# A change to a kernel

A Trainium2 kernel in raw Bass. Each change is traced through the code before it is run; then its result is given, and at the end why.

## The inputs

From the reference program:

~~~python
D_MODEL = 1024
BATCH = 1
SEQ = 256
DEPTH = 1
GRID_W = 64
CTX_LEN = 256
CHUNK = 64
GLA_HEADS = 4
GLA_DK = 64
GLA_DV = 128
GLA_GATE_RANK = 16
GLA_GATE_TAU = 16.0
RET_HEADS = 4
RET_DK = 128
RET_DV = 128
RET_GAMMA_EXP0 = 5
ROPE_BASE = 10000.0
N_EXPERTS = 16
EC_CAPACITY_FACTOR = 2
EXPERT_FF = 1408
N_ADA = 6
EPS = 1e-6
GLA_QK = GLA_HEADS * GLA_DK
GLA_V = GLA_HEADS * GLA_DV
RET_QK = RET_HEADS * RET_DK
RET_V = RET_HEADS * RET_DV
MIX_WIDTH = GLA_V + RET_V
IN_WIDTHS = (GLA_QK, GLA_QK, GLA_V, 2 * GLA_GATE_RANK, GLA_V, RET_QK, RET_QK, RET_V, RET_V)
IN_WIDTH = sum(IN_WIDTHS)
IN_SPLIT_POINTS = tuple(int(p) for p in np.cumsum(IN_WIDTHS)[:-1])
F32 = jnp.float32
DEPTH_2 = 2
D_MIX = D_MODEL
N_MIXERS = 4
GROUP_W = D_MIX // N_MIXERS
N_PARTS = 10
D_IN = N_PARTS * GROUP_W
CONV_A_K = 31
DIFF_HEADS = 4
DIFF_DQK = GROUP_W // (2 * DIFF_HEADS)
DIFF_DV = 2 * DIFF_DQK
ROPE_HALF = DIFF_DQK // 2
Q_BLOCK = 128
CHUNK_2 = 128
SG_GROUPS = 4
CONV_D_K = 3
def setup_inputs(seed=0):
    out = dict(first_inputs(seed))
    for name, value in second_inputs(seed + 1).items():
        if name != "x":
            out[name + "_2"] = value
    return out
def setup_inputs(seed=0):
    import zlib
    import numpy as np
    out = dict(_drawn_inputs(seed))
    spreads = {}
    factors = {'norm1_w': 4.676,
     'gla_gate_b': 5.121,
     'gla_norm_w': 8.0,
     'ret_norm_w': 7.799,
     'norm2_w': 5.976,
     'conv_a_b_2': 8.0,
     'ln_a_g_2': 7.263,
     'ln_a_b_2': 64.0,
     'lam_q1_2': 4.025,
     'lam_k1_2': 5.82,
     'lam_q2_2': 8.0,
     'lam_k2_2': 8.0,
     'subln_g_2': 7.027,
     'sg_ln_g_2': 7.622,
     'sg_ln_b_2': 64.0,
     'sg_b_2': 7.55,
     'norm2_g_2': 3.54}
    for name, (base, spread) in spreads.items():
        noise = np.random.default_rng([zlib.crc32(name.encode()), seed]).standard_normal(out[name].shape)
        drawn = base * np.exp(spread * noise) if base else spread * noise
        out[name] = jnp.asarray(drawn.astype(out[name].dtype))
    for name, factor in factors.items():
        out[name] = (out[name] * factor).astype(out[name].dtype)
    return out
~~~

## The kernel

This version passes the check below. Parts that the changes do not touch are left out, as marked.

~~~python
from contextlib import ExitStack
import numpy as np
import concourse.bass as bass
from concourse import mybir
F32 = mybir.dt.float32
F32R = mybir.dt.float32r
ACT = mybir.ActivationFunctionType
ALU = mybir.AluOpType
AX = mybir.AxisListType
P = 128
T = 256
N2 = 2 * T
D = 1024
KT = D // P
# ... lines 15 to 28 left out
SLOT = 4096
# ... lines 30 to 32 left out
def offsets(parts, base=0):
    out, at = {}, base
    for name, size in parts:
        out[name] = (at, size)
        at += size
# ... lines 38 to 44 stand in the diff
V2_PARTS = [("caw", 62), ("cab", 2), ("lag", 2), ("lab", 2), ("cdw", 6), ("subg", 1), ("sglng", GW),
            ("sglnb", GW), ("sgb", 2 * P), ("lam", 4 * DQ)]
C0_AT, C0_N = offsets(C0_PARTS)
C1_AT, C1_N = offsets(C1_PARTS)
C2_AT, C2_N = offsets(C2_PARTS)
V0_AT, V0_N = offsets(V0_PARTS)
V2_AT, V2_N = offsets(V2_PARTS)
def shape_constants():
    f = np.float32
    p = np.arange(P)
    j, i = p[:, None], p[None, :]
    same = (j // CH) == (i // CH)
    c0 = {"ident": np.eye(P), "ones": np.ones((P, P)),
          "sel2": (p[:, None] % 32 == np.arange(8)[None, :]),
          "slot1": (p[:, None] % CAP) + 1, "iota32": np.broadcast_to(np.arange(CAP) + 1, (P, CAP)),
          "incl": j <= i}
    tok = np.arange(T)
    pos = np.stack([tok // 64, tok % 64]).astype(f)
# ... lines 63 to 72 stand in the diff
    msk = np.stack([ii >= jj, jj >= ii], 1)
    qpos = np.broadcast_to(np.stack([tok + 1, T - tok]), (P, 2, T))
    t2 = np.arange(2)[None, :] * P + p[:, None]
    kpos = np.broadcast_to(np.stack([T - 1 - t2, t2], 2)[..., None], (P, 2, 2, 4))
    pc, ic = (p % CH)[:, None], np.arange(CH)[None, :]
    c1 = {"prefI": (j <= i) & same, "sufI": (j >= i) & same,
# ... lines 79 to 85 stand in the diff
    ang2 = (inv2[d % 8][:, None] * np.where((d < 16)[:, None], pos[0][None], pos[1][None])).astype(f)
    rot2 = np.zeros((P, P))
    for m in range(P):
# ... lines 89 to 92 left out
    c2 = {"cos2": np.cos(ang2), "sin2": np.sin(ang2), "rot2": rot2, "ones64": (j // 64) == (i // 64)}
    def pack(parts, c):
        return np.ascontiguousarray(np.concatenate(
            [np.asarray(c[n]).astype(f).reshape(P, size) for n, size in parts], 1))
    return pack(C0_PARTS, c0), pack(C1_PARTS, c1), pack(C2_PARTS, c2)
def build(nc, ap, out):
    with ExitStack() as ctx:
        TOTAL = 53003
        big = ctx.enter_context(nc.sbuf_tensor("big", [P, TOTAL], F32))
        PB = [ctx.enter_context(nc.psum_tensor(f"bank{i}", [P, 512], F32))[:, :] for i in range(8)]
        BIG_AT = nc.sbuf_base - 4 * TOTAL
        sems = {}
        def S(name):
# ... lines 106 to 112 stand in the diff
        KV_AT = PERS - 4 * N2
        ARENA1 = 3 * SLOT
        ARENA2 = NSLOT * SLOT
# ... lines 116 to 129 left out
        resid = pers_view("resid", KT, N2)
# ... lines 131 to 143 left out
        def c0(name, *dims):
            return view(PERS + names2["c0"][0] + C0_AT[name][0], *dims)
        def c1(name, *dims):
            return view(PERS + names2["cR"][0] + C1_AT[name][0], *dims)
        def c2(name, *dims):
            return view(PERS + names2["cR"][0] + C2_AT[name][0], *dims)
        def v0(name, *dims):
            return view(PERS + names2["v0"][0] + V0_AT[name][0], *dims)
        SW_AT = names2["cR"][0] + C2_N
# ... lines 153 to 159 stand in the diff
            return view(s * SLOT, *dims)
        B1, b1_end = offsets([
            ("gq", 512), ("gk", 512), ("gktm", 1024), ("gv", 2048), ("gz", 512), ("rktm", 1024),
            ("rv", 2048), ("sgg", 1024), ("srg", 1024), ("la", 2048), ("rq", 1024), ("rk", 1024),
            ("kw", 1024), ("kwr", 2048), ("Sg", 2048), ("Sr", 1024), ("ke", 1024), ("EA", 1024),
            ("wgz", 256), ("gw", 512), ("lg", 16), ("wk", 16)], ARENA1)
        assert b1_end <= PERS, (b1_end, PERS)
# ... lines 167 to 170 left out
        gz = b1("gz", N2)
        part = view(PERS - 3 * 512, 3, 512)
        sgg, srg = b1("sgg", 4, T), b1("srg", 4, T)
# ... lines 174 to 183 left out
        gw = b1("gw", 512)
        lg = b1("lg", 2, 8)
        wk = b1("wk", 2, 8)
        H_AT = PERS + names2["h"][0]
# ... lines 188 to 248 left out
        assert b4_end <= KV_AT, (b4_end, KV_AT)
# ... lines 250 to 262 left out
        assert B4["WT"][0] + 1024 == B4["E"][0] + 1024 + KT * 256
# ... lines 264 to 267 left out
        mix = h
        def weights_to(u):
            if u % 4 < 2:
# ... lines 271 to 277 stand in the diff
        assert bc_end <= KV_AT
        def cc(name, *dims):
            return view(BC[name][0], *dims)
        c_x = resid[:, :, T:N2]
# ... lines 282 to 296 left out
        def c_evicted(n):
            own = C_TILES[n][0]
            return S("c_out_" + own), sum(t[0] == own for t in C_TILES[:n + 1])
# ... lines 300 to 319 left out
        def parts32r(name, off, *dims):
            n = int(np.prod(dims))
            a = nc.alloc_sbuf_tensor_at(name, [P, n], F32R, offset=BIG_AT + 4 * off)[:, :]
            return a.rearrange("p (a b) -> p a b", a=dims[0]) if len(dims) == 2 else a
# ... lines 324 to 328 left out
        h_lo = [parts32r(f"h_lo{k}", H_AT + k * N2, N2) for k in range(KT)]
# ... lines 330 to 335 left out
        h1_hi = [parts32r(f"h1_hi{c}", ARENA2 + SLOT + (8 + 4 * c) * T, 4, T) for c in range(2)]
        assert ARENA2 + SLOT + 16 * T <= PERS and H_AT % 8 == 0
        RAW = 260
        RAW_HI, RAW_LO = KV_AT - 184, ARENA2 + SLOT + 16 * T
        assert RAW_HI >= b4_end and RAW_HI + KT * RAW <= PERS and RAW_HI % 8 == 0
        assert RAW_LO + KT * RAW <= RAW_HI and RAW_LO % 8 == 0
        r_hi, r_lo = (parts32r(name, at, KT, RAW) for name, at in (("raw_hi", RAW_HI), ("raw_lo", RAW_LO)))
# ... lines 343 to 354 left out
        hh1 = [parts32r(f"hh1_{k}", 2 * SLOT + k * N2, N2) for k in range(KT)]
        W1_AT = B1["kw"][0]
# ... lines 357 to 364 stand in the diff
            return slot(g % 2, KT, 512)[:, 4 * (u % 2):4 * (u % 2) + 4, p * 256:(p + 1) * 256]
        def unit1(t, u):
# ... lines 367 to 403 left out
        def bc(a, axis, shape):
            return a.unsqueeze(axis).to_broadcast(shape)
        def proj1_pairs():
            s = float(P) ** -0.5
            def fm(dst, m, func=None):
                return (P, T, None, m % 2 * P, "A", dst[:, m, :], func)
            def tm(dst, p):
                return [(P, 512, 2 * x, 0, "D", dst[:, 2 * x:2 * x + 2, p * 256:(p + 1) * 256], None)
                        for x in range(2)]
            out = [[fm(gq, m, 0.125) for m in range(2)],
                   tm(gktm, 0)]
            out += [tm(gv, 0) + [(P, T, "turned", m, "A", gk[:, m, :], None) for m in range(2)], tm(gv, 1)]
            out += [[(P, 512, 2, 0, "A", rktm[:, 0:2, p * 256:(p + 1) * 256], s)]
                    + [fm(rk, 2 * p + m, s) for m in range(2)] for p in range(2)]
            out += [[fm(rq, 2 * p + m) for m in range(2)] for p in range(2)]
            out += [tm(rv, p) for p in range(2)]
            for dst in (sgg, srg):
                out += [[fm(dst, 2 * p + m, "silu") for m in range(2)] for p in range(2)]
            return out
        def proj1_tiles():
            pairs = proj1_pairs()
            return [[(None,) * 5 + (t[4],) for t in pairs[2 * g] + pairs[2 * g + 1]] for g in range(7)]
# ... lines 426 to 431 stand in the diff
            def add(self, owner):
                self.owner.append(owner)
                return len(self.owner) - 1
            def emptied(self, n):
                o = self.owner[n]
                return S("tile_out_" + o), sum(1 for x in self.owner[:n + 1] if x == o)
# ... lines 438 to 489 left out
        ADA_FIRST, ADA_MIX, ADA_LATE = 4, 13, 22
# ... lines 491 to 511 left out
        def _(sp):
# ... lines 513 to 520 left out
            sp.dma_start(big[:, PERS + names2["c0"][0]:PERS + names2["c0"][0] + C0_N], ap["c0"]).then_inc(S("first_in"), 16)
            sp.dma_start(big[:, PERS + names2["v0"][0]:PERS + names2["v0"][0] + V0_N], ap["v0"]).then_inc(S("first_in"), 16)
            sp.dma_start(resid[:, :, 0:T], ap["xT"]).then_inc(S("tokens_in"), 16)
            sp.dma_start(resid[:, :, T:N2], ap["ctxT"]).then_inc(S("tokens_in"), 16)
# ... lines 525 to 533 left out
            def ada_own(i):
                sp.wait_ge(S("ada_ps"), ada_last(i, ada_place))
# ... lines 536 to 573 left out
            sp.wait_ge(S("ada_ps"), ADA_LATE)
# ... lines 575 to 581 left out
            sp.wait_ge(S("ada_ps"), 24)
# ... lines 583 to 638 left out
            for q in range(4):
                sp.wait_ge(S("final"), 2 * q + 2)
                sp.dma_start(out[:, 2 * q:2 * q + 2, :], resid[:, 2 * q:2 * q + 2, 0:T]).then_inc(S("stored"), 16)
            sp.wait_ge(S("stored"), 64)
        @block.gpsimd
# ... lines 644 to 652 stand in the diff
            at = PERS + names2["cR"][0]
            pool.dma_start(big[:, at:at + C2_N], ap["c2"]).then_inc(S("second_in"), 16)
            pool.dma_start(big[:, at + C2_N:at + C2_N + 1024], ap["sgw"]).then_inc(S("second_in"), 16)
            at = PERS + V2_BASE
            pool.dma_start(big[:, at:at + 2 * V2_N], ap["v2"]).then_inc(S("second_in"), 16)
            for n in range(4):
                pool.wait_ge(S("htm_out"), n + 1)
                tt_, kh = n % 2, n // 2
                for x in range(2):
                    i_ = nc.gpsimd.tensor_tensor(htm_lo[tt_ * 4 + 2 * kh + x], htm_full[:, tt_, kh, x * T:(x + 1) * T],
                                                 htm_hi[:, tt_, kh * 512 + x * T:kh * 512 + (x + 1) * T].bitcast(F32), ALU.subtract)
                i_.then_inc(S("htm_lo"), 1)
            pool.wait_ge(S("ada_ps"), 23)
            for v in range(28 + 64):
# ... lines 667 to 670 left out
                elif v < 28:
# ... lines 672 to 677 left out
        def _(pe):
            used = [0] * NSLOT
            tiles = Tiles()
# ... lines 681 to 683 left out
            def mm(o, l, r, start=True, stop=True):
                return nc.tensor.matmul(o, l, r, start=start, stop=stop)
# ... lines 686 to 689 left out
            def ada_rows(i):
# ... lines 691 to 706 left out
                m.then_inc(S("ada_ps"), 1)
                if i == last - 1:
                    ada_open.append(ada_batch(i))
            def ada_columns():
                while ada_open:
# ... lines 712 to 716 left out
                    if first in (4, 12):
                        pe.wait_ge(S("mod_out"), 4 + first // 12)
# ... lines 719 to 774 left out
            def split_product(o, st, mv, first, last):
                mm(o, st[0], mv[0], first, False)
                mm(o, st[1], mv[0], False, False)
                return mm(o, st[0], mv[1], False, last)
# ... lines 779 to 789 left out
            first = proj1_pairs()[0]
            for _, _, _, _, owner, _, _ in first:
                tiles.add(owner)
            for k in range(KT):
# ... lines 794 to 803 left out
                for x, (_, N, _, col, _, _, _) in enumerate(first):
                    m = split_product(PB[x][:, 0:N], tuple(v[:, col:col + P] for v in w),
                                      (hh1[k][:, 0:N], h_lo[k][:, 0:N]), k == 0, k == KT - 1)
                    if k == KT - 1:
# ... lines 808 to 823 stand in the diff
                    if p == 0:
                        continue
                    t = tiles.add(owner)
                    bank_free(t)
                    if tt == "turned":
                        pe.wait_ge(*tiles.emptied(len(proj1_pairs()[0])))
# ... lines 830 to 835 left out
                    for y in range(1 if tt is None else 2):
                        for k in range(KT):
                            w = first_parts(p, k)
                            if tt is None:
                                m = split_product(PB[t % 4][:, 0:N], tuple(v[:, col:col + P] for v in w),
                                                  (hh1[k][:, 0:N], h_lo[k][:, 0:N]), k == 0, k == KT - 1)
                            else:
                                c_ = slice((tt + y) * P, (tt + y + 1) * P)
# ... lines 844 to 851 stand in the diff
                        pe.wait_ge(*tiles.emptied(q))
                        pe.wait_ge(S("ada_part"), 5)
# ... lines 854 to 877 stand in the diff
                    mm(PB[4][:, 0:256], c1("sufC", P), c0t[:, 0:256], True, False)
                    mm(PB[4][:, 0:256], ones, c1t[:, 0:256], False, True)
                    mm(PB[4][:, 256:512], c1("prefC", P), c0t[:, 256:512]).then_inc(S("decay_ps"), 1)
                    mm(PB[5][:, 0:256], c1("sufC", P), c1t[:, 0:256])
                    mm(PB[5][:, 256:512], ones, c0t[:, 256:512], True, False)
                    mm(PB[5][:, 256:512], c1("prefC", P), c1t[:, 256:512], False, True).then_inc(S("decay_ps"), 1)
                    for tt in range(2):
                        mm(PB[6 + tt][:, 0:256], c1("sufS", P), la[:, tt, 0:256])
                        mm(PB[6 + tt][:, 256:512], c1("prefS", P), la[:, tt, 256:512]).then_inc(S("decay_ps"), 1)
            for x in ("A", "D"):
                pe.wait_ge(S("tile_out_" + x), tiles.owner.count(x))
            ada_step(13)
            for d in range(2):
                pe.wait_ge(S("decay_out"), d + 1)
                for ht in range(2):
                    for tt in range(2):
                        m = mm(PB[4 + d][:, ht * 256 + tt * P:ht * 256 + (tt + 1) * P],
                               la[:, tt, d * 256 + ht * P:d * 256 + (ht + 1) * P],
                               c1("prefI" if d == 0 else "sufI", P))
# ... lines 897 to 976 left out
                m.then_inc(S("hnorm_ps"), 1)
            ada_columns()
# ... lines 979 to 985 stand in the diff
                if hh >= 2:
                    pe.wait_ge(S("ret_step"), hh - 1)
# ... lines 988 to 1047 left out
            pe.wait_ge(S("tile_out_D"), tiles.owner.count("D"))
# ... lines 1049 to 1076 left out
            mm(PB[5][:, E:2 * E], c0("incl", P), mk[:, 1, :], False, True).then_inc(S("router_ps"), 1)
# ... lines 1078 to 1094 left out
            def gather_rest(k):
                pe.wait_ge(S("routed"), 8)
                pe.wait_ge(S("xeT_out"), min(k + 1, 2) if k < 4 else k - 1)
                if k == 3:
                    pe.wait_ge(S("mod_out"), 6)
# ... lines 1100 to 1294 left out
            for layer in range(2):
# ... lines 1296 to 1370 left out
                for g, group in enumerate(proj2_tiles(layer)):
                    if g == 4:
                        pe.wait_ge(S("tile_out_A"), A_TILES_BEFORE[layer] + n_a(proj2_tiles(layer)[:3]))
# ... lines 1374 to 1384 left out
                for x in ("A", "D"):
                    pe.wait_ge(S("tile_out_" + x), tiles.owner.count(x))
# ... lines 1387 to 1457 left out
                pe.wait_ge(*tiles.emptied(OUT2_AT[layer] + 5))
# ... lines 1459 to 1465 left out
                def mlp_pe(i, paired):
# ... lines 1467 to 1485 left out
                    if paired:
                        pe.wait_ge(S("mod_out"), 7 + layer)
# ... lines 1488 to 1509 left out
        def _(act):
# ... lines 1511 to 1513 left out
            def ada_out(*chunks):
                for i in chunks:
# ... lines 1516 to 1518 left out
                    act.wait_ge(S("ada_ps"), i + 1)
# ... lines 1520 to 1541 left out
            A(lg[:, 1, :], v0("rdl", 8), ACT.Abs).then_inc(S("exp_log"), 1)
# ... lines 1543 to 1552 left out
            for t in range(4):
                A(h[:, t, :], resid[:, t, :], ACT.Square).then_inc(S("sq_a"), 1)
# ... lines 1555 to 1557 left out
            def w1_high(u):
                if u % 4 == 0:
                    act.wait_ge(S(f"slot_full{u // 4 % 2}"), 16 * (u // 4 % 2 + u // 8 + 1))
                if u >= NWB:
                    act.wait_ge(S("tile_in"), PAIR_END[(u - NWB) // 2])
                A(unit1(w1_hi, u), unit1_raw(u), ACT.Copy).then_inc(S("w_hi_ready"), 1)
            def first_high(first, s_):
                c_ = slice(s_ * T, (s_ + 1) * T)
                for k in range(first, first + 4):
                    act.wait_ge(S(("h_scaled", "cx_scaled")[s_]), k + 1)
                    A(hh1[k][:, c_], h[:, k, c_], ACT.Identity, bias=modv[:, 0, k, s_:s_ + 1]) \
# ... lines 1569 to 1581 left out
            for p, pair in enumerate(proj1_pairs()):
# ... lines 1583 to 1585 left out
                    for tt in range(4):
                        act.wait_ge(S("gate_ps"), tt + 1)
                        A(la[:, tt, :], PB[(6, 4)[tt % 2]], ACT.Copy).then_inc(S("gate_out"), 1)
# ... lines 1589 to 1595 stand in the diff
                        src = PB[n % 4][0:M, 0:N]
                        if tt not in (None, "turned"):
                            src = src.rearrange("p (t n) -> p t n", n=256)
# ... lines 1599 to 1602 left out
                        i_.then_inc(S("tile_out_A"), 1)
# ... lines 1604 to 1608 left out
                if p == 0:
                    act.wait_ge(S("gate_in"), 32)
                    A(wgz_hi, wgz, ACT.Copy).then_inc(S("wgz_split"), 1)
# ... lines 1612 to 1673 left out
            for mt in range(KT):
                act.wait_ge(S("tile_out_D"), n_d(proj1_tiles()) + 1 + mt + 1)
                A(h[:, mt, 0:T], resid[:, mt, 0:T], ACT.Square).then_inc(S("sq_a"), 1)
# ... lines 1677 to 1791 left out
            for half in range(2):
                act.wait_ge(S("acc_done"), 2 * E - 1 + half)
                for t in range(4 * half, 4 * half + 4):
                    A(h[:, t, 0:T], resid[:, t, 0:T], ACT.Square).then_inc(S("sq_a"), 1)
# ... lines 1796 to 1808 left out
            for layer in range(2):
# ... lines 1810 to 1834 left out
                for group in proj2_tiles(layer):
                    for M, N, tok_major, _, _, owner, dst, func in group:
                        j = n - PROJ2_AT[layer]
                        if owner == "A":
# ... lines 1839 to 1844 left out
                            A(dst, src, FUNC[func], scale=scale, accum_out=total).then_inc(S("tile_out_A"), 1)
# ... lines 1846 to 1848 left out
                        if j == 17:
                            act.wait_ge(S("tile_out_A"), A_TILES_BEFORE[layer] + n_a(proj2_tiles(layer)) - 2)
# ... lines 1851 to 1906 left out
                for q in range(KT):
                    w_high(layer, 20 + q + NWB)
                    act.wait_ge(S("tile_out_D"), D_TILES_AFTER_OUT[layer] - KT + q + 1)
# ... lines 1910 to 1912 left out
                    A(sq_out[:, q, 0:nf], resid[:, q, 0:nf], ACT.Square).then_inc(S("sq_a"), 1)
                    A(r_hi[:, q, 0:nf], resid[:, q, 0:nf], ACT.Copy, scale=asc[:, 3 + 2 * layer, q, 0:1]) \
                        .then_inc(S("h_hi_ready"), 1)
                    if layer == 0:
                        A(h[:, q, T:N2], resid[:, q, T:N2], ACT.Square).then_inc(S("cx_sq"), 1)
# ... lines 1918 to 1925 left out
                def mlp_round(i, last, context=False):
                    for n in range(16):
# ... lines 1928 to 1947 left out
                        if n >= 12 and last:
                            nx = T
                            for dt in (2 * q, 2 * q + 1):
                                act.wait_ge(S("y_out"), 64 * layer + 56 + dt + 1 + 4)
                                A(h[:, dt, 0:nx], resid[:, dt, 0:nx], ACT.Square).then_inc(S("sq_a"), 1)
# ... lines 1953 to 1964 left out
        def _(dve):
# ... lines 1966 to 1969 left out
            def tt(o, a, b, op):
                return V.tensor_tensor(o, a, b, op)
# ... lines 1972 to 2021 left out
            for t in range(4, KT):
                tt(h[:, t, :], resid[:, t, :], resid[:, t, :], ALU.mult).then_inc(S("sq_d"), 1)
            def modulation(cols, steps, bank):
                dve.wait_ge(S("ada_cols"), cols)
                for layer, first, last in steps:
                    tt(modv[:, layer, first:last, :],
                       PB[bank][:, 2 * first:2 * last].rearrange("p (a b) -> p a b", b=2),
                       bc(v0("bada", 3, 48)[:, layer, first:last], 2, [P, last - first, 2]), ALU.add) \
                        .then_inc(S("mod_out"), 1)
                    mods[0] += 1
                dve.wait_ge(S("mod_out"), mods[0])
# ... lines 2033 to 2048 left out
            def first_apply(first, s_):
                c_ = slice(s_ * T, (s_ + 1) * T)
                for k in range(first, first + 5):
                    if k < first + 4:
                        V.scalar_tensor_tensor(h[:, k, c_], resid[:, k, c_], asc[:, 0, k, s_:s_ + 1], rs[:, c_],
                                               ALU.mult, ALU.mult).then_inc(S(("h_scaled", "cx_scaled")[s_]), 1)
                    if k > first:
                        dve.wait_ge(S(("h_hi_ready", "cx_hi")[s_]), k)
                        V.scalar_tensor_tensor(h_lo[k - 1][:, c_], h[:, k - 1, c_], modv[:, 0, k - 1, s_:s_ + 1],
                                               hh1[k - 1][:, c_].bitcast(F32), ALU.add, ALU.subtract) \
# ... lines 2059 to 2067 left out
            first_apply(4, 0)
            w1_low(2)
            w1_low(3)
# ... lines 2071 to 2085 stand in the diff
                    if owner == "D":
                        dve.wait_ge(S("tile_in"), n + 1)
                        V.tensor_copy(dst, PB[n % 4][0:M, 0:N].rearrange("p (t n) -> p t n", n=256)) \
                            .then_inc(S("tile_out_D"), 1)
# ... lines 2090 to 2097 stand in the diff
                if p == 0:
                    dve.wait_ge(S("wgz_split"), 1)
                    tt(wgz_lo, wgz, wgz_hi.bitcast(F32), ALU.subtract).then_inc(S("wgz_split"), 1)
# ... lines 2101 to 2104 left out
                if p == 7:
# ... lines 2106 to 2108 left out
                    V.scalar_tensor_tensor(lg[:, 0, :], v0("rdl", 8), 0.0, lg[:, 1, :], ALU.min, ALU.subtract) \
                        .then_inc(S("la_lg_wk"), 1)
                    dve.wait_ge(S("c1_in"), 32)
                    dve.wait_ge(S("la_lg_wk"), 2)
                    tt(wk, c1("kpos", 2, 8), bc(lg[:, 0, :], 1, [P, 2, 8]), ALU.mult).then_inc(S("la_lg_wk"), 1)
            dve.wait_ge(S("decay_out"), 2)
            for x in range(2):
                i_ = tt(kw[:, x, :].rearrange("p (a b) -> p a b", a=2), kw[:, x, :].rearrange("p (a b) -> p a b", a=2),
                        bc(gktm[:, 2 + x, :], 1, [P, 2, 256]), ALU.mult)
# ... lines 2118 to 2140 left out
            tt(kd, em, bc(gk2, 1, [P, 2, 512]), ALU.mult).then_inc(S("gla_step"), 1)
# ... lines 2142 to 2162 left out
            for hp2 in range(2):
                i_ = tt(prt[:, 4 * hp2:4 * hp2 + 4, :], PB[4 + hp2][:, :].rearrange("p (a b) -> p a b", a=4),
                        bc(c1("cmask", P), 1, [P, 4, P]), ALU.mult)
# ... lines 2166 to 2175 left out
            for x in range(2):
                for d in range(2):
                    i_ = tt(kwr[:, x, d, :].rearrange("p (a b) -> p a b", a=4), rktm[:, x, :].rearrange("p (a b) -> p a b", a=4),
                            bc(wk[:, x, d * 4:d * 4 + 4], 2, [P, 4, P]), ALU.mult)
            i_.then_inc(S("kwr_ready"), 1)
            dve.wait_ge(S("mixer_ps"), 3)
            dve.wait_ge(S("j_out"), 2)
            for hp in range(2):
# ... lines 2184 to 2190 stand in the diff
            def decayed_queries(hh):
                dve.wait_ge(S("dec_in"), RH + hh + 1)
                q2 = rqd[:, hh, :].rearrange("p (a b) -> p a b", a=2)
                tt(q2, q2, bc(rq[:, hh, :], 1, [P, 2, T]), ALU.mult).then_inc(S("dec_ready"), 1)
# ... lines 2195 to 2198 left out
            def head_roots(g):
# ... lines 2200 to 2202 left out
                tt(view(B1["la"][0] + 1024 * g, 8, P), bc(ident, 1, [P, 8, P]), bc(rs[:, x], 2, [P, 8, P]), ALU.mult) \
                    .then_inc(S("hn_step"), 1)
            def head_mix(g, banks):
                o_, w_, dst = ((og, "gnorm", mix_g), (orr, "rnorm", mix_r))[g]
                for hh in range(4):
                    i_ = V.scalar_tensor_tensor(dst[:, hh, :], o_[:, hh, :], v0(w_, 4)[:, hh:hh + 1],
# ... lines 2209 to 2242 left out
            for mt in range(KT):
                dve.wait_ge(S("tile_in"), n + 1)
                V.scalar_tensor_tensor(resid[:, mt, 0:T], out1_bank(mt), modv[:, 0, 16 + mt, 0:1], resid[:, mt, 0:T],
                                       ALU.mult, ALU.add).then_inc(S("tile_out_D"), 1)
# ... lines 2247 to 2255 left out
            tt(aff, lgt, bc(sm[:, 0:2], 2, [P, 2, E]), ALU.subtract).then_inc(S("routed"), 1)
# ... lines 2257 to 2259 left out
            tt(aff, aff, bc(sm[:, 4:6], 2, [P, 2, E]), ALU.mult).then_inc(S("routed"), 1)
# ... lines 2261 to 2359 left out
            def c_mixer_step(step):
# ... lines 2361 to 2387 left out
                if step == C_LN - 1:
# ... lines 2389 to 2392 left out
                    tt(c_sv, c_sv, bc(v2(0, "sglnb", GW), 1, [P, 2, GW]), ALU.add).then_inc(S("svn_ready"), 1)
# ... lines 2394 to 2411 left out
                if step == C_LN + 2:
                    dve.wait_ge(S("ln_std"), 1)
                    link(V.reciprocal(c_rs, c_rs))
                    tt(c_tg, c_tg, bc(c_rs[:, 0, :], 1, [P, 2, T]), ALU.mult).then_inc(S("ln_out"), 1)
# ... lines 2416 to 2495 left out
            for layer in range(2):
# ... lines 2497 to 2539 left out
                for g, group in enumerate(proj2_tiles(layer)[:2]):
                    for x, (M, N, _, _, _, owner, dst, func) in enumerate(group):
                        if owner == "D":
                            dve.wait_ge(S("tile_in"), n + 1)
                            dve.wait_ge(S("tile_out_A"), a_out)
                            tt(dst, PB[n % 4][0:M, 0:N].rearrange("p (s t) -> p s t", s=ns),
                               func[1].rearrange("p (s t) -> p s t", s=ns), ALU.mult).then_inc(S("tile_out_D"), 1)
# ... lines 2547 to 2551 left out
                        if g:
                            if x == 0:
                                dve.wait_ge(S("tile_out_D"), d_out[0])
# ... lines 2555 to 2582 left out
                def mixer_step(u):
# ... lines 2584 to 2588 left out
                    if u == 0:
                        dve.wait_ge(S("tile_out_D"), d_out[0])
# ... lines 2591 to 2612 left out
                    if u == 4:
                        dve.wait_ge(S("tile_out_A"), A_TILES_BEFORE[layer] + n_a(proj2_tiles(layer)))
# ... lines 2615 to 2670 left out
                def modulation2(x):
                    dve.wait_ge(S("ada2_cols"), 3 * x + 3)
                    rows = slice(24 * x, 24 * x + 24)
                    tt(modv[:, 2, rows, :], PB[7][:, 256 + 48 * x:304 + 48 * x].rearrange("p (a b) -> p a b", b=2),
                       bc(v0("bada", 3, 48)[:, 2, rows], 2, [P, 24, 2]), ALU.add).then_inc(S("mod_out"), 1)
                    dve.wait_ge(S("mod_out"), 7 + x)
# ... lines 2677 to 2681 left out
                for dt in range(KT):
                    dve.wait_ge(S("tile_in"), n + dt + 1)
                    add_residual(dt, PB[(n + dt) % 4], 16).then_inc(S("tile_out_D"), 1)
# ... lines 2685 to 2760 left out
def pack_inputs(inputs):
    I = {k: np.asarray(v) for k, v in inputs.items()}
# ... lines 2763 to 2766 left out
    def rows(a):
        return np.broadcast_to(a.reshape(1, -1), (P, a.size))
    c0, c1, c2 = shape_constants()
    arr = {"xT": fm(I["x"][0]), "ctxT": fm(I["ctx"][0]), "ctx2T": fm(I["ctx_2"][0]), "c0": c0, "c1": c1, "c2": c2}
    cv = [I["c"][0], I["c_ctx"], I["c_2"][0], I["c_ctx_2"]]
    norms = [I["norm1_w"][0], I["norm2_w"][0], I["final_norm_w"], I["norm1_g_2"][0], I["norm1_g_2"][1],
             I["norm2_g_2"][0], I["norm2_g_2"][1], I["final_g_2"]]
    bada = [I["b_ada"][0], I["ada_b_2"][0], I["ada_b_2"][1]]
    arr["v0"] = np.ascontiguousarray(np.concatenate(
        [vec(a) for a in cv + norms + bada] + [vec(I["gla_norm_w"][0]), vec(I["ret_norm_w"][0]),
                                               rows(I["ret_decay_logit"][0])], 1))
    per = []
    for l in range(2):
        sgb = I["sg_b_2"][l]
        sgb = sgb.reshape(2, 2, 1, P)
        sgb = np.broadcast_to(sgb, (2, 2, 64, P)).transpose(1, 2, 0, 3).reshape(P, 2 * P)
        lam = np.concatenate([I["lam_q1_2"][l], I["lam_k1_2"][l], I["lam_q2_2"][l], I["lam_k2_2"][l]])
        per += [I["conv_a_w_2"][l].T.reshape(2, P, 31).transpose(1, 0, 2).reshape(P, 62),
                vec(I["conv_a_b_2"][l]), vec(I["ln_a_g_2"][l]), vec(I["ln_a_b_2"][l]),
                I["conv_d_w_2"][l].T.reshape(2, P, 3).transpose(1, 0, 2).reshape(P, 6),
                np.concatenate([I["subln_g_2"][l], I["subln_g_2"][l]]).reshape(P, 1),
                rows(I["sg_ln_g_2"][l]), rows(I["sg_ln_b_2"][l]), sgb, rows(lam)]
# ... lines 2789 to 2798 stand in the diff
        return np.stack([w[:, :, a:a + n].transpose(1, 0, 2) for a in starts])
    ada, halves, ffs = range(0, 6 * D, 512), range(0, D, 512), range(0, D_FF, 512)
    arr["w_ada"] = blocks(I["w_ada"][0], ada, 512)
    arr["w_in"] = blocks(I["w_in"][0], PROJ1, 512)
    arr["wgz"] = blocks(I["w_in"][0], [1024], 32)[0]
    arr["w_out"] = blocks(I["w_out"][0], halves, 512)
    for name in ("w_exp_gate", "w_exp_up"):
        arr[name] = np.ascontiguousarray(I[name][0].reshape(E, 4, 2, P, FF).transpose(0, 1, 3, 2, 4))
    arr["w_exp_down"] = np.ascontiguousarray(I["w_exp_down"])
    arr["ada_w_2"] = np.stack([blocks(w, ada, 512) for w in I["ada_w_2"][:1]])
    arr["w_in_2"] = np.stack([blocks(w, [a * GW for a in PARTS2], 512) for w in I["w_in_2"]])
    arr["w_out_2"] = np.stack([blocks(w, halves, 512) for w in I["w_out_2"]])
    arr["mlp_w1_2"] = np.stack([blocks(w, ffs, 512) for w in I["mlp_w1_2"]])
    def columns(w, starts, n):
        return blocks(w, starts, n).reshape(len(starts), P, -1)
    w0 = I["w_in_2"][0]
    fm_at = {0: (256, 384, 0, 128), 1: (0, 128, 256, 384), 2: (0, 128, 256, 384), 3: (0, 0, 256, 384), 4: (0, 0, 256, 384)}
    arr["u_in_2"] = np.concatenate(
        [w0[512 * (j % 2):512 * (j % 2 + 1), PARTS2[j // 4] * GW:][:, :GW].reshape(4, P, GW).transpose(1, 0, 2).reshape(1, P, -1)
         if j in (12, 13, 16, 17) else columns(w0, [PARTS2[j // 4] * GW + fm_at[j // 4][j % 4]], P) for j in range(20)])
    arr["u_out_2"] = columns(I["w_out_2"][0], range(0, D, P), P)
# ... lines 2820 to 2837 left out
~~~

## The check

Each version is built for the chip and then run in the instruction-level simulator with its race detector on. The run must end, and the outputs must be finite and agree with the reference within bounds. A version can fail by a data race, a semaphore race, a deadlock, NaN or inf, wrong values, a read of memory that it has not written, or a refusal by the build. The simulator fills memory that was never written with NaN and refuses most reads of bytes that still belong to an earlier tile.

## Change 1, to the kernel above

~~~diff
--- before.py
+++ after.py
@@ -38,7 +38,7 @@
     return out, at
 C0_PARTS = [("ident", P), ("ones", P), ("sel2", 8), ("slot1", 1), ("iota32", CAP), ("incl", P)]
 C1_PARTS = [("prefI", P), ("sufI", P), ("prefIm", P), ("sufIm", P), ("sufS", P), ("prefS", P),
-            ("sufC", P), ("prefC", P), ("cos1", T), ("sin1", T), ("rot1", P), ("rel", 4 * T),
+            ("sufC", P), ("prefC", P), ("cos1", T), ("sin1", T), ("rel", 4 * T),
             ("msk", 4 * T), ("qpos", 2 * T), ("kpos", 16), ("cmask", 2 * CH)]
 C2_PARTS = [("cos2", T), ("sin2", T), ("rot2", P), ("ones64", P)]
 V0_PARTS = [("cv", 4 * KT), ("norms", 8 * KT), ("bada", 3 * 48), ("gnorm", 4), ("rnorm", 4), ("rdl", 8)]
@@ -63,10 +63,6 @@
     inv = (10000.0 ** (-np.arange(32, dtype=f) / 32)).astype(f)
     ang = np.concatenate([inv[:, None] * pos[0], inv[:, None] * pos[1]], 0).astype(f)
     ang = np.concatenate([ang, ang], 0)
-    rot1 = np.zeros((P, P))
-    for m in range(64):
-        rot1[m + 64, m] = -1.0
-        rot1[m, m + 64] = 1.0
     jj = (np.arange(2)[None, :, None] * P + p[:, None, None])
     ii = tok[None, None, :]
     rel = np.stack([np.maximum(ii - jj, 0), np.maximum(jj - ii, 0)], 1)
@@ -79,7 +75,7 @@
           "prefIm": ((j <= i) & same) * 1.0 - ((j % CH <= CH // 2 - 1) & same) * 1.0,
           "sufIm": ((j >= i) & same) * 1.0 - ((j % CH >= CH // 2) & same) * 1.0,
           "sufS": (j > i) & same, "prefS": (j < i) & same, "sufC": j > i, "prefC": j < i,
-          "cos1": np.cos(ang), "sin1": np.sin(ang), "rot1": rot1, "rel": rel, "msk": msk,
+          "cos1": np.cos(ang), "sin1": np.sin(ang) * np.where(np.arange(P) < 64, -1.0, 1.0)[:, None], "rel": rel, "msk": msk,
           "qpos": qpos, "kpos": kpos, "cmask": np.stack([pc <= ic, pc >= ic], 1)}
     inv2 = (10000.0 ** (-np.arange(0, 16, 2, dtype=f) / 16)).astype(f)
     d = p % 32
@@ -106,7 +102,7 @@
             if name not in sems:
                 sems[name] = ctx.enter_context(nc.semaphore(name))
             return sems[name]
-        names2, pers = offsets([("resid", KT * N2), ("h", KT * N2), ("c0", C0_N), ("cR", C1_N), ("v0", V0_N),
+        names2, pers = offsets([("resid", KT * N2), ("h", KT * N2), ("c0", C0_N), ("cR", C1_N + P), ("v0", V0_N),
                                 ("wr", KT * E), ("csil", 2 * KT * 32 + 10), ("modv", 3 * 96), ("asc", 6 * 16),
                                 ("rs", N2), ("rm", 16)])
         PERS = TOTAL - pers
@@ -153,7 +149,7 @@
         V2_BASE = SW_AT + 2 * 4 * P
         def v2(layer, name, *dims):
             return view(PERS + V2_BASE + layer * V2_N + V2_AT[name][0], *dims)
-        assert C2_N + 2 * 4 * P + 2 * V2_N <= C1_N
+        assert C2_N + 2 * 4 * P + 2 * V2_N <= C1_N + P
         sgw = view(PERS + SW_AT, 2, 4, P)
         ident, ones, sel2 = c0("ident", P), c0("ones", P), c0("sel2", 4, 2)
         def slot(s, *dims):
@@ -271,7 +267,7 @@
                 return WT[:, u % 4, :].rearrange("p (a b) -> p a b", a=2)
             return mix[:, 4 - 2 * (u % 4 - 1):6 - 2 * (u % 4 - 1), 0:T]
         part2, dg = view(PERS + V2_BASE + 2 * V2_N, 256), view(PERS + V2_BASE + 2 * V2_N + 256, 2, P)
-        assert V2_BASE - names2["cR"][0] + 2 * V2_N + 512 <= C1_N
+        assert V2_BASE - names2["cR"][0] + 2 * V2_N + 512 <= C1_N + P
         BC, bc_end = offsets([
             ("qf", 512), ("uf", 512), ("sv", 512), ("bg", 512), ("tg", 512), ("tc", 512), ("glu", 2 * (T + 30)),
             ("cx", 2 * (T + 2)), ("E", 1024), ("WT", T), ("s4", 64), ("rs", 768)], b3_end)
@@ -357,8 +353,8 @@
         assert B1["EA"][0] + B1["EA"][1] - W1_AT == 2 * NWB * WU and W1_AT % 8 == 0
         w1_hi = [parts32r(f"w1_hi{n}", W1_AT + n * WU, WU) for n in range(NWB)]
         w1_lo = [parts32r(f"w1_lo{n}", W1_AT + (NWB + n) * WU, WU) for n in range(NWB)]
-        wgz_hi = parts32r("wgz_hi", b1_end, KT * 32).rearrange("p (k n) -> p k n", k=KT)
-        wgz_lo = parts32r("wgz_lo", b1_end + KT * 32, KT * 32).rearrange("p (k n) -> p k n", k=KT)
+        wgz_parts = parts32r("wgz_parts", b1_end, KT, 64)
+        wgz_hi, wgz_lo = wgz_parts[:, :, 0:32], wgz_parts[:, :, 32:64]
         UNITS1 = 28
         def unit1_raw(u):
             g, p = u // 4, u // 2 % 2
@@ -426,6 +422,10 @@
         PROJ1_END = [int(x) for x in np.cumsum([len(g) + (n == 1) for n, g in enumerate(proj1_tiles())])]
         PAIR_END = [int(x) for x in np.cumsum([len(g) + (n == 2) for n, g in enumerate(proj1_pairs())])]
         ROPE1 = [(rk, 0), (rk, 1), (rq, 0), (rq, 1)]
+        def n_a1(p):
+            return sum(t[4] == "A" for pair in proj1_pairs()[:p] for t in pair)
+        def rope_turned(n):
+            return sgg[:, 2 * (n % 2):2 * (n % 2) + 2, :]
         class Tiles:
             def __init__(self):
                 self.owner = []
@@ -644,9 +644,17 @@
         def _(pool):
             pool.wait_ge(S("ada_ps"), ADA_FIRST)
             pool.dma_start(wgz, ap["wgz"]).then_inc(S("gate_in"), 16)
-            pool.dma_start(gw[0:33, :], ap["gw"]).then_inc(S("gate_in"), 16)
+            pool.dma_start(gw[0:65, :], ap["gw"]).then_inc(S("gate_in"), 16)
             pool.dma_start(big[:, PERS + names2["cR"][0]:PERS + names2["cR"][0] + C1_N], ap["c1"]).then_inc(S("c1_in"), 16)
             pool.dma_start(wr, ap["wr"]).then_inc(S("c1_in"), 16)
+            pool.wait_ge(S("ada_ps"), ADA_MIX)
+            for n, (src, half) in enumerate(ROPE1):
+                pool.wait_ge(S("tile_out_A"), n_a1(5 + n))
+                if n >= 2:
+                    pool.wait_ge(S("rope_out"), n - 1)
+                for a in (0, 64):
+                    pool.dma_start(rope_turned(n)[a:a + 64], src[64 - a:128 - a, 2 * half:2 * half + 2, :]) \
+                        .then_inc(S(f"rope_in{n % 2}"), 16)
             pool.wait_ge(S("la_lg_wk"), 1)
             pool.dma_start(resid[:, :, T:N2], ap["ctx2T"]).then_inc(S("second_in"), 16)
             pool.wait_ge(S("mix1_ready"), 2)
@@ -808,16 +816,6 @@
                         m.then_inc(S("tile_in"), 1)
             for c in range(2):
                 used[c] += (4, 3)[c]
-            def rope_product(n):
-                src, half = ROPE1[n]
-                pe.wait_ge(*tiles.emptied(PAIR_END[4 + n] - 1))
-                if n == 0:
-                    pe.wait_ge(S("c1_in"), 32)
-                elif n == 1:
-                    pe.wait_ge(S("mod_out"), 5)
-                else:
-                    pe.wait_ge(S("rope_out"), n - 1)
-                mm(PB[6 + n % 2], c1("rot1", P), src[:, 2 * half:2 * half + 2, :]).then_inc(S("rope_ps"), 1)
             for p, pair in enumerate(proj1_pairs()):
                 pe.wait_ge(S("w_lo_ready"), 2 * p + 2 + LEAD)
                 for x, (_, N, tt, col, owner, _, _) in enumerate(pair):
@@ -844,8 +842,6 @@
                                 m = split_product(PB[t % 4][:, y * 256:(y + 1) * 256],
                                                   (hh1[k][:, c_], h_lo[k][:, c_]), w, k == 0, k == KT - 1)
                     m.then_inc(S("tile_in"), 1)
-                    if p == 9 and x == 0:
-                        rope_product(3)
                     if p == 1 and x == 1:
                         ada_step(5)
                     if p == 4 and x == 0:
@@ -854,24 +850,23 @@
                         for tt_ in range(4):
                             if tt_ >= 2:
                                 pe.wait_ge(S("gate_out"), tt_ - 1)
-                            m = mm(PB[(6, 4)[tt_ % 2]], gz[0:33, tt_ * P:(tt_ + 1) * P], gw[0:33, :])
+                            m = mm(PB[(6, 4)[tt_ % 2]], gz[0:65, tt_ * P:(tt_ + 1) * P], gw[0:65, :])
                             m.then_inc(S("gate_ps"), 1)
                 if p == 1:
                     q = tiles.add("D")
                     bank_free(q)
                     pe.wait_ge(S("wgz_split"), 2)
                     for k in range(KT):
-                        m = split_product(PB[q % 4][0:32, 0:N2], (wgz_hi[:, k, :], wgz_lo[:, k, :]),
-                                          (hh1[k], h_lo[k]), k == 0, k == KT - 1)
+                        mm(PB[q % 4][0:64, 0:N2], wgz_parts[:, k, :], hh1[k], k == 0, False)
+                        m = mm(PB[q % 4][0:64, 0:N2], wgz_parts[:, k, :], h_lo[k], False, k == KT - 1)
                     m.then_inc(S("tile_in"), 1)
                 if p in PROJ1_ADA:
                     if p == 4:
                         pe.wait_ge(S("gate_out"), 4)
                     ada_step(*PROJ1_ADA[p])
-                if 6 <= p <= 8:
-                    rope_product(p - 6)
                 if p == 10:
-                    pe.wait_ge(S("rope_out"), 4)
+                    pe.wait_ge(S("c1_in"), 32)
+                    pe.wait_ge(S("mod_out"), 5)
                     pe.wait_ge(S("ada_part"), 7)
                     pe.wait_ge(S("la_lg_wk"), 1)
                     c0t, c1t = la[:, 2, :], la[:, 3, :]
@@ -979,7 +974,7 @@
             pe.wait_ge(S("hn_step"), 1)
             head_squares(0, og_sq)
             ada_step(20)
-            pe.wait_ge(S("rk_ready"), 1)
+            pe.wait_ge(S("rope_out"), 4)
             pe.wait_ge(S("Sr_out"), 1)
             def ret_scores(hh):
                 b = hh % 2
@@ -1589,7 +1584,7 @@
                 if p == 1:
                     ada_out(5)
                 if p == 10:
-                    act.wait_ge(S("rk_ready"), 1)
+                    act.wait_ge(S("rope_out"), 4)
                 for M, N, tt, _, owner, dst, func in pair:
                     if owner == "A":
                         act.wait_ge(S("tile_in"), n + 1)
@@ -2071,15 +2066,13 @@
             first_apply(4, 1)
             def rope(n):
                 src, half = ROPE1[n]
-                sh, tmp = src[:, 2 * half:2 * half + 2, :], sgg[:, 2 * (n % 2):2 * (n % 2) + 2, :]
-                dve.wait_ge(S("ada_ps"), ADA_MIX)
-                dve.wait_ge(S("rope_ps"), n + 1)
-                tt(tmp, PB[6 + n % 2][:, :].rearrange("p (a b) -> p a b", a=2), bc(c1("sin1", T), 1, [P, 2, T]), ALU.mult) \
-                    .then_inc(S("rope_out"), 1)
+                sh, turned = src[:, 2 * half:2 * half + 2, :], rope_turned(n)
+                if n == 0:
+                    dve.wait_ge(S("c1_in"), 32)
+                dve.wait_ge(S(f"rope_in{n % 2}"), 32 * (n // 2 + 1))
+                tt(turned, turned, bc(c1("sin1", T), 1, [P, 2, T]), ALU.mult)
                 link(tt(sh, sh, bc(c1("cos1", T), 1, [P, 2, T]), ALU.mult))
-                i_ = tt(sh, sh, tmp, ALU.add)
-                if n == 3:
-                    i_.then_inc(S("rk_ready"), 1)
+                tt(sh, sh, turned, ALU.add).then_inc(S("rope_out"), 1)
             n = 0
             for p, pair in enumerate(proj1_pairs()):
                 for M, N, tt_, _, owner, dst, func in pair:
@@ -2090,8 +2083,8 @@
                     n += 1
                 if p == 1:
                     dve.wait_ge(S("tile_in"), n + 1)
-                    V.memset(gz[32:33, :], 1.0)
-                    V.tensor_copy(gz[0:32, :], PB[n % 4][0:32, 0:N2]).then_inc(S("tile_out_D"), 1)
+                    V.memset(gz[64:65, :], 1.0)
+                    V.tensor_copy(gz[0:64, :], PB[n % 4][0:64, 0:N2]).then_inc(S("tile_out_D"), 1)
                     n += 1
                 for u in range(2 * p + NWB, min(2 * p + NWB + 2, UNITS1)):
                     w1_low(u)
@@ -2184,7 +2177,7 @@
                 i_ = tt(og[:, 2 * hp:2 * hp + 2, :], og[:, 2 * hp:2 * hp + 2, :],
                         PB[6 + hp][:, :].rearrange("p (a b) -> p a b", a=2), ALU.add)
             i_.then_inc(S("gla_step"), 1)
-            dve.wait_ge(S("rk_ready"), 1)
+            dve.wait_ge(S("rope_out"), 4)
             def scored(hh):
                 dve.wait_ge(S("rsc_ps"), hh + 1)
                 tt(pr[:, hh, :], PB[4 + hh % 2], dec[hh], ALU.mult).then_inc(S("ret_step"), 1)
@@ -2789,10 +2782,11 @@
     arr["v2"] = np.ascontiguousarray(np.concatenate(per, 1))
     arr["sgw"] = np.ascontiguousarray(I["sg_w_2"].transpose(3, 0, 1, 2).reshape(P, -1))
     arr["wr"] = np.ascontiguousarray(I["w_router"][0].reshape(KT, P, E).transpose(1, 0, 2))
-    gw = np.zeros((33, 512), np.float32)
-    gw[0:16, 0:256] = I["gla_gate_w"][0, 0]
-    gw[16:32, 256:512] = I["gla_gate_w"][0, 1]
-    gw[32] = I["gla_gate_b"][0].reshape(-1)
+    gw = np.zeros((65, 512), np.float32)
+    for g in range(2):
+        gw[32 * g:32 * g + 16, 0:256] = I["gla_gate_w"][0, 0]
+        gw[32 * g + 16:32 * g + 32, 256:512] = I["gla_gate_w"][0, 1]
+    gw[64] = I["gla_gate_b"][0].reshape(-1)
     arr["gw"] = gw
     def blocks(w, starts, n):
         w = w.reshape(KT, P, -1)
~~~

### Trace

**Step 1. The hunks in order.**
1. `C1_PARTS` loses `rot1` (128 columns).
2. The `rot1` constant is gone, and `sin1` gets a sign of -1 on rows below 64.
3. `names2`: `cR` becomes `C1_N + P`. Two asserts get the same `+ P`.
4. `wgz_hi` and `wgz_lo` become slices of one F32R tensor `wgz_parts` [128, 8, 64].
5. New helpers `n_a1` and `rope_turned` (a view of `sgg`).
6. Pool loads `gw[0:65]`, waits on `ada_ps`, and issues eight SBUF-to-SBUF DMAs counted on `rope_in0/1`.
7. PE loses `rope_product` (banks 6 and 7, `rope_ps`). The gate contraction becomes 65 rows. The gate projection writes 64 rows. At `p == 10` the waits change.
8. PE, ACT and DVE wait on `rope_out` 4 in place of `rk_ready` 1.
9. DVE `rope` reads `turned` from SBUF, and `rope_out` moves to its last add.
10. DVE writes `gz[64:65]` and `gz[0:64]`.
11. Host `gw` becomes [65, 512].

**Step 2. Sign and rotation.** The old matmul gave out[m] = -src[m+64] and out[m+64] = src[m] for m < 64. With `a = 0` the DMA copies `src[64:128]` to `turned[0:64]`; with `a = 64` it copies `src[0:64]` to `turned[64:128]`. The minus sits on `sin1` rows 0 to 63. The product with `sin1` therefore equals the old one. The factor is [128, 1] against `ang` of [128, 256], so it broadcasts.

**Step 3. Layout.** `C1_N` is now 1024+512+1024+1024+512+16+128 = 4240, and `cR` is 4368, the former size. `PERS` does not move. `C2_N` is 768, `sgw` 1024, 2 x `V2_N` 1942; with 512 more that is 4246. It exceeds 4240 but fits 4368, which explains the `+ P`. The c1 DMA fills 4240 columns and every `c1()` name lies inside them. No printed line still names `rot1`.

**Step 4. Are the new F32R parts in bounds and written?** `wgz_parts` covers 8*64 = 512 words from `b1_end`, exactly the two old blocks. `b1_end` is 12288+22816 = 35104 and `PERS` is 38200; `part` starts at 36664, above 35616. ACT writes `wgz_hi`, DVE writes `wgz_lo`, and PE waits `wgz_split` 2 before reading the joined operand.

**Step 5. Gate values.** For k = 0 the `hh1` matmul starts the group and the `h_lo` one accumulates; k = 3 only accumulates; k = 7 ends on `h_lo`. Rows 0 to 31 hold hi·(hh1+h_lo), rows 32 to 63 lo·(hh1+h_lo). The output is 64 rows by 512 fp32, one bank as the Trainium skill's PSUM page demands.

`gw` repeats both gate matrices at rows 0 and 32, so the second product adds the two parts. The old code dropped lo·lo; including it only brings the sum closer. The bias is row 64, and `V.memset(gz[64:65, :], 1.0)` supplies the one. All 65 contraction rows of `gz` and `gw` are written. `tile_out_D` rides on the later DVE copy, and PE waits `tiles.emptied(q)`. `gw` is covered because ACT waits `gate_in` 32 before `wgz_split`.

**Step 6. Does Pool read finished tiles?** Pairs 4 and 5 hold `rk`, pairs 6 and 7 `rq`. For n = 0 Pool waits `n_a1(5)`, the A tiles of pairs 0 to 4; for n = 3, `n_a1(8)`, through pair 7. Tuple index 4 is the owner. ACT alone raises `tile_out_A`, in its strict FIFO. DVE changes `sh` in place only after `rope_in` reaches its full count, so the read is over. The source halves for other n are different columns or another tensor.

**Step 7. Can `rope_in` be met by the wrong DMA?** n = 0 gives 32 on `rope_in0`. n = 2 adds 32 only after Pool saw `rope_out` 1, which comes after DVE waited for 32. DVE then waits 64. n = 1 and n = 3 do the same on `rope_in1` with `rope_out` 2. The Trainium skill's DMA page warns that partial counts of shared semaphores prove nothing; here both DMAs of one n must finish fully, and two n's never overlap on one name.

**Step 8. The `turned` buffer.** n = 0 and 2 use `sgg[:, 0:2]`, n = 1 and 3 `sgg[:, 2:4]`. Overwriting at n = 2 follows the final add of rope 0, since `rope_out` is now on that add. The region may have served ada weights; Pool waits `ADA_MIX`, the wait DVE formerly held. ACT's SiLU tiles for `sgg` start at pair 10, behind `rope_out` 4.

Inside `rope`, the first product carries no increment and the last add reads it. Between them stands `link(tt(sh, ...))`, a later instruction on the same queue. The body of `link` is left out; elsewhere it wraps an operation that the next one reads, so its name suggests a completion wait. If so, the earlier product in the FIFO is finished too, and the skill's VectorE page says one intervening DVE operation removes the stale read.

**Step 9. Is a cycle made?** `ada_ps` 13: the old DVE wait on it preceded `rope_out` 1, which PE itself needed at p = 8, so PE reaches 13 without this chain. `ada_step(13)` after the loop makes the fourteenth. Rope 3 needs ACT pair 7, Pool and `rope_out` 2, all before pair 10. ACT's wait at pair 10 replaces one met by the same rope 3. DVE's calls to `rope` are in lines left out, but the new condition needs less PE progress than `rope_ps` 4 did. Pool's later `la_lg_wk` wait and loads are only delayed.

**Step 10. What did removed PE waits protect?** `c1_in` 32 and `mod_out` 5 came with `rope_product`; both now precede the decay matmuls at `p == 10`, the first printed users of c1 and of bank 7. `rope_out` 4 guarded DVE's reads of banks 6 and 7, which no longer occur. Gate reads of banks 4 and 6 end at `gate_out` 4, awaited at p = 4. DVE gets its own `c1_in` wait at n = 0. Later queries and scores wait `rope_out` 4 on PE and DVE.

**Step 11. Operands.** The DMA is fp32 to fp32, [64, 2, 256] on both sides, partitions in dim 0, so no cast or partition step arises. The DVE operands all start at partition 0; `gz[64:65]` starts at a quadrant edge.

**Step 12. Weighing.** No fault stands. The riskiest new access is Pool's DMA write into `sgg`, closed by `ada_ps` 13 in front, `pool.wait_ge(S("rope_out"), n - 1)` between reuses and ACT's `rope_out` 4 behind. The remaining doubt is in unseen lines. The forecast is a pass.

Verdict before the run: it passes the check (chance of passing: 86 in 100).

### Result

The version passed the check. It also gave the right result on a Trainium2 chip.

## Why change 1 passed

A near version failed with a semaphore race:

~~~text
SemaphoreRace: DVE (I-11928) waits for semaphore $137 rope_in >= 32, which can be met by Pool (I-713) (incremented it to 16), Pool (I-714) (incremented it to 32) and also by Pool (I-716) (incremented it to 48), Pool (I-717) (incremented it to 64): on hardware the wait may pass after either.
~~~

From that version to this one:

~~~diff
--- before.py
+++ after.py
@@ -655,5 +655,5 @@
                 for a in (0, 64):
                     pool.dma_start(rope_turned(n)[a:a + 64], src[64 - a:128 - a, 2 * half:2 * half + 2, :]) \
-                        .then_inc(S("rope_in"), 16)
+                        .then_inc(S(f"rope_in{n % 2}"), 16)
             pool.wait_ge(S("la_lg_wk"), 1)
             pool.dma_start(resid[:, :, T:N2], ap["ctx2T"]).then_inc(S("second_in"), 16)
@@ -2070,5 +2070,5 @@
                 if n == 0:
                     dve.wait_ge(S("c1_in"), 32)
-                dve.wait_ge(S("rope_in"), 32 * (n + 1))
+                dve.wait_ge(S(f"rope_in{n % 2}"), 32 * (n // 2 + 1))
                 tt(turned, turned, bc(c1("sin1", T), 1, [P, 2, T]), ALU.mult)
                 link(tt(sh, sh, bc(c1("cos1", T), 1, [P, 2, T]), ALU.mult))
~~~

The easiest place to break is the completion count of Pool's turning DMAs. Pool issues two per n, and n = 0 and n = 1 have no `rope_out` wait between them, so four can be in flight. The Trainium skill's DMA page says a DMA's engines finish independently and that two DMAs sharing a semaphore can fill each other's count.

The near version put all of them on `S("rope_in")`. Its message shows DVE's wait for 32 open to Pool I-713 and I-714 (likely n = 0) and also to I-716 and I-717 (likely n = 1). DVE could then multiply a `turned` half not yet landed and overwrite `sh` while the DMA still reads it.

This version counts on `S(f"rope_in{n % 2}")` and waits for `32 * (n // 2 + 1)`, that is 32, 32, 64, 64. On one name the next pair, n + 2, is issued only after `pool.wait_ge(S("rope_out"), n - 1)`, which waits for 1 at n = 2 and 2 at n = 3. That increment sits on the last add of rope n - 2, after DVE has passed its full count. The simulator and the chip run both agree.

The trace in hindsight. The forecast was right. Step 7 decided it: two DMAs of 16 per n, names alternating by parity, and reuse held behind `rope_out` 1 and 2. The near version's message shows that this count is a real place to fail. Step 12 calls the DMA write into `sgg` the riskiest access, but its list of guards leaves out the `rope_in` count, the one the near version got wrong.

Recounted and agreeing: 4240 and 4368 columns, 4246 needed, `b1_end` 35104, `PERS` 38200.

Step 8 rested on the left-out body of `link`, and step 9 partly on the unseen DVE calls to `rope` and on what `ada_step(13)` completes. The pass shows no race or deadlock there in the simulator; the correct chip run is one observation, not a proof of every order.

To carry over. When a change moves data by several DMAs that may be in flight together, check that every count a consumer waits for can be met only by its own DMAs: a separate semaphore per in-flight slot, with each later increment on it ordered after the consumer's wait or after the increments which that wait counts.
